# A change to a kernel

A Trainium2 kernel in raw Bass. Each change is traced through the code before it is run; then its result is given, and at the end why.

## The inputs

From the reference program:

~~~python
D_MODEL = 1024
BATCH = 1
SEQ = 512
DEPTH = 1
N_META = 16
BLOCK = 128
META_PAD = BLOCK - N_META
RET_HEADS = 4
RET_DK = D_MODEL // 8
RET_DV = D_MODEL // 4
DIFF_HEADS = 8
DIFF_HD = D_MODEL // 16
DIFF_VD = 2 * DIFF_HD
CONV_WIDTH = D_MODEL
CONV_K = 3
N_BRANCH = 3
BRANCH_W = D_MODEL
D_FF = 4 * D_MODEL
EPS = 1e-6
NEG_INF = -1e30
IN_WIDTHS = (RET_HEADS * RET_DK, RET_HEADS * RET_DK, RET_HEADS * RET_DV, RET_HEADS * RET_DV,
             2 * DIFF_HEADS * DIFF_HD, 2 * DIFF_HEADS * DIFF_HD, DIFF_HEADS * DIFF_VD,
             CONV_WIDTH, CONV_WIDTH, CONV_WIDTH, N_BRANCH * D_MODEL)
D_IN = sum(IN_WIDTHS)
GRID_W = 64
CTX_LEN = 256
N_HEADS_NA = 8
HEAD_DIM_NA = 64
WIN_H = 8
WIN_W = 16
NA_QCOLS = 16
NA_KCOLS = 32
N_HEADS_MLA = 8
MLA_Q_RANK = 768
MLA_KV_RANK = 256
MLA_NOPE_DIM = 64
MLA_ROPE_DIM = 32
MLA_V_DIM = 64
D_FF_2 = 2816
ROPE_BASE = 10000.0
RMS_EPS = 1e-6
ATTN_QBLOCK = 128
N_MOD = 9
HALF_STEP = 0.5
NA_WIDTH = N_HEADS_NA * HEAD_DIM_NA
def setup_inputs(seed=0):
    out = dict(first_inputs(seed))
    for name, value in second_inputs(seed + 1).items():
        if name != "x":
            out[name + "_2"] = value
    return out
def setup_inputs(seed=0):
    import zlib
    import numpy as np
    out = dict(_drawn_inputs(seed))
    spreads = {}
    factors = {'diff_subln_w': 7.076,
     'norm2_w': 3.551,
     'final_norm_w': 2.859,
     'norm_g_2': 5.271,
     'b_gate_2': 5.153,
     'g_q_lora_2': 8.0,
     'g_kv_lora_2': 8.0,
     'rpb_2': 8.0}
    for name, (base, spread) in spreads.items():
        noise = np.random.default_rng([zlib.crc32(name.encode()), seed]).standard_normal(out[name].shape)
        drawn = base * np.exp(spread * noise) if base else spread * noise
        out[name] = jnp.asarray(drawn.astype(out[name].dtype))
    for name, factor in factors.items():
        out[name] = (out[name] * factor).astype(out[name].dtype)
    return out
~~~

## The kernel

This version passes the check below. Parts that the changes do not touch are left out, as marked.

~~~python
import math
from contextlib import ExitStack
import numpy as np
import concourse.bass as bass
from concourse import mybir
F32 = mybir.dt.float32
F32R = mybir.dt.float32r
ALU = mybir.AluOpType
ACT = mybir.ActivationFunctionType
AX = mybir.AxisListType.X
P = 128
D = 1024
KC = D // P
SEQ = 512
META = 16
T1 = META + SEQ
CTX = 256
T2 = CTX + SEQ
NT = SEQ // P
EPS = 1e-6
NEG = -1e30
TILES = [(0, META)] + [(META + P * t, P) for t in range(NT)]
# ... lines 23 to 30 left out
NA_H, NA_HD = 8, 64
W_QA, W_KA, W_VA, W_CQ, W_CKV, W_KR, W_G2 = 0, 512, 1024, 1536, 2304, 2560, 2592
QR, KVR = 768, 256
NOPE, ROPE, VD = 64, 32, 64
# ... lines 35 to 38 left out
V_STARTS = [0, 64, 128, 192, 256, 320, 384]
NV = len(V_STARTS)
_C = {}
def _layout():
    at = 0
# ... lines 44 to 49 left out
def shape_constants():
# ... lines 51 to 74 left out
    half = 8
# ... lines 76 to 86 left out
class Count:
    def __init__(self, base, *terms):
        self.base, self.terms = base, terms
    def __add__(self, n):
        return Count(self.base + n, *self.terms)
    @property
    def slot(self):
        return self.base % 2
    def value(self, add=0):
        v = self.base + add
        for reg, step in self.terms:
            v = reg * step + v
        return v
    def turns(self):
        return Count(self.base // 2, *((reg, step // 2) for reg, step in self.terms))
# ... lines 102 to 104 left out
def turn(i, base, step):
    return count(base, (i, step))
# ... lines 107 to 109 left out
def val(count):
    return count.value() if isinstance(count, Count) else count
# ... lines 112 to 130 left out
U_NC = U_FA + 48 + 20
NC = 4 + 4 + 2 + 1
U_NA = U_NC + NC
U_LORA = U_NA + 12
# ... lines 135 to 142 left out
GS = [(0, SEQ)]
GM = [(META, SEQ)]
def build(nc, I, out):
    with ExitStack() as ctx:
# ... lines 147 to 151 left out
        def at(name, off, shape, dt=F32):
            return nc.alloc_sbuf_tensor_at(name, [P] + list(shape), dt, offset=base0 + off)
# ... lines 154 to 176 left out
        PH = top[0]
# ... lines 178 to 185 left out
        X = at("x1", PH, [KC, T1])
# ... lines 187 to 253 left out
        XM = KC * SEQ * 4
        XC = KC * CTX * 4
        H2H = at("h2_hi", PH + XM, [KC, SEQ], F32R)
        H2L = at("h2_lo", PH + 2 * XM, [KC, SEQ], F32R)
# ... lines 258 to 266 left out
        EE = E + 16 * T2
# ... lines 268 to 285 left out
        kct = at("ctx_k", EE + 4 * T2, [4, CTX])
# ... lines 287 to 289 left out
        NA_OH = at("na_oT_hi", U2, [4, SEQ], F32R)
        NA_OL = at("na_oT_lo", U2 + 8192, [4, SEQ], F32R)
        L2 = U2 + 16384
        o = L2
        nB = at("na_bias", o, [3, NA_H, 256]); o += 3 * NA_H * 1024
        nqs = [at("na_q0", o, [SEQ]), at("na_q1", E + 4 * T2, [SEQ])]; o += 2048
# ... lines 296 to 305 stand in the diff
        ckvT = at("ckv", o, [2, T2]); o += 8 * T2
        CKH = at("ckv_hi", o, [2, T2], F32R); o += 8 * T2
        CKL = at("ckv_lo", o, [2, T2], F32R); o += 8 * T2
        cqT = at("cq", o, [6, SEQ]); o += 6 * 2048
        CQ = o
# ... lines 311 to 335 left out
        G = [ps(f"unit_acc{s}", 1024) for s in range(2)]
        A = [ps(f"aux{s}", 1024) for s in range(2)]
# ... lines 338 to 375 left out
        ap_lo = sem("ap_lo")
# ... lines 377 to 396 left out
        n_qk = sem("na_qk"); n_log = sem("na_log"); n_exp = sem("na_exp"); n_tr = sem("na_tr"); n_at = sem("na_at")
        n_pv = sem("na_pv"); n_o = sem("na_o_out"); n_vt = sem("na_vt"); n_v = sem("na_v_ready")
        n_tab = sem("na_bias_ready"); n_bias = sem("na_bias_head_ready")
# ... lines 400 to 424 left out
        def ctx_kc(r):
            return 6 if r >= 60 else KC
        def ctx_landed(eng, v):
            s, turns = ctx_slot(v), (v.base - U_CX) // 4
            eng.wait_ge(raw_landed[s], 16 * (turns + 1 + (U_CX // 2 if s < 2 else 0)))
# ... lines 430 to 435 stand in the diff
        block = ctx.enter_context(nc.Block())
        @block.sync
        def _(sp):
            sp.dma_start(const[:, :], I["const"]).then_inc(const_in, 16)
            row = 0
# ... lines 441 to 444 left out
            for t, (q0, n) in enumerate(TILES):
# ... lines 446 to 454 left out
            def load_ada(q, group, piece):
# ... lines 456 to 459 left out
                sp.dma_start(araw[q.slot][:, :, :],
                             I["w_ada_2"][0, r:r + 2 * P, bass.ds(val(group) * ADA_W, ADA_W)].rearrange(
                                 "(k p) n -> p k n", p=P)).then_inc(ada_landed[q.slot], 16)
            def cols(name, at_, n=P, j=None, r0=0, rn=D):
                w = I[name][0] if j is None else I[name][0, j]
                return w[r0:r0 + rn, bass.ds(at_, n)]
# ... lines 466 to 620 left out
        def _(pe):
            def tr(dst, src, k=P, k0=0):
                return pe.transpose(dst, src, ident[k0:k0 + k, k0:k0 + k])
            def unit(u, hi, lo, geo, kc=KC, n=P, ready=None, part=None, ws=None):
                w_hi, w_lo = (wh[u.slot], wl[u.slot]) if ws is None else (wh[ws], wl[ws])
                k0, k1 = part or (0, kc)
                if k0 == 0:
                    pe.wait_ge(lo_split, val(u + 1))
                    pe.wait_ge(evicted[u.slot], val(u.turns() + 1))
                s = u.slot
                for k in range(k0, k1):
                    if ready is not None:
                        pe.wait_ge(ready[0], ready[1] + k + 1)
                    for i, (w, x) in enumerate(((w_hi, hi), (w_hi, lo), (w_lo, hi))):
                        for j, (a, m) in enumerate(geo):
                            last = pe.matmul(G[s][0:n, 512 * j:512 * j + m], w[:, k, 0:n], x[:, k, a:a + m],
                                             start=(k == 0 and i == 0), stop=(k == kc - 1 and i == 2))
                if k1 == kc:
                    last.then_inc(unit_done, 1)
# ... lines 640 to 691 left out
            def retention(h):
# ... lines 693 to 717 left out
                for t, (q0, n) in reversed(QT):
                    dst = A[0][:, (t - 1) * RET_DV:t * RET_DV]
                    for c in range(t, -1, -1):
                        k0, kn = TILES[c]
# ... lines 722 to 753 left out
            def diff_head(i, e, more):
                u = turn(i, U_DIFF + 3 * e, 6)
                dq, dk = dqs[e], dks[e]
                def fill(k, k0, k1):
                    if more:
                        unit(u + 3 + k, HH, HL, G1 if k else GM, part=(k0, k1))
                def cnt(k):
                    return turn(i, k + 4 * e, 8)
                def qk(t):
                    q0, n = TILES[t]
                    if t < 4:
                        pe.wait_ge(d_log, val(cnt(4 - t)))
                    w = q0 + n
                    qa = q0 - META
                    for m in range(2):
                        r = slice(64 * m, 64 * m + 64)
                        last = pe.matmul(A[0][0:n, 512 * m:512 * m + min(w, 512)], dq[r, qa:qa + n],
                                         dk[r, 0:min(w, 512)], start=True, stop=True)
                    if w > 512:
                        for m in range(2):
                            r = slice(64 * m, 64 * m + 64)
                            last = pe.matmul(A[1][0:n, 512 * m:512 * m + w - 512], dq[r, qa:qa + n],
                                             dk[r, 512:w], start=True, stop=True)
                    last.then_inc(d_qk, 1)
                def transpose_p(t):
                    q0, n = TILES[t]
                    pe.wait_ge(d_att, val(cnt(5 - t)))
                    if t < 4:
                        pe.wait_ge(d_at, val(cnt(4 - t)))
                    p = dL[t % 2][0]
                    for c in range(t, 0, -1):
                        tr(A[1][:, 512 + P * (c - 1):512 + P * (c - 1) + n],
                           p[0:n, TILES[c][0]:TILES[c][0] + P], n)
                    tr(meta_pT(t, n), p[0:n, 0:META], n).then_inc(d_tr, 1)
                def pv(t):
                    q0, n = TILES[t]
                    pe.wait_ge(d_at, val(cnt(5 - t)))
                    if t < 4:
                        pe.wait_ge(d_o, val(cnt(4 - t)))
                    for c in range(t, -1, -1):
                        kn = TILES[c][1]
                        last = pe.matmul(A[1][0:n, 256:384], dT[t % 2][0:kn, c, 0:n], dV[0:kn, c, :],
                                         start=(c == t), stop=(c == 0))
                    last.then_inc(d_pv, 1)
                for k in range(2):
                    pe.wait_ge(evicted[(u + k).slot], val((u + k).turns() + 2))
                pe.wait_ge(br_lo, val(turn(i, KC + e, 2)))
# ... lines 801 to 809 left out
                pe.wait_ge(d_v, val(turn(i, 1 + e, 2)))
# ... lines 811 to 825 left out
                pe.wait_ge(d_on, val(turn(i, 1 + e, 2)))
# ... lines 827 to 921 left out
            def swiglu(base, ap0, f0, ctx_sums=None):
# ... lines 923 to 925 left out
                for part in range(2):
# ... lines 927 to 939 left out
                    unit(Count(base + 17 + 24 * part), UH2, UL2, GS)
                    with pe.Fori(1, 4) as i:
                        for e in range(2):
                            unit(Count(base + 16 + e + 24 * part, (i, 2)), UH2, UL2, GS)
                with pe.Fori(0, 6) as n:
                    for e in range(2):
                        unit(Count(base + 48 + e, (n, 2)), H2H, H2L, GS)
                chunkwise(Count(base + 60), UH2, UL2, GS, 6, Count(f0 + 16))
                for n in range(1, KC):
                    unit(Count(base + 60 + n), UH2, UL2, GS, kc=6)
# ... lines 950 to 952 left out
            def na_ctx(k):
                unit(Count(U_NC + k), HCH, HCL, GC, n=QK if k == NC - 1 else P, ready=(ap_lo, 4 * KC))
# ... lines 955 to 965 left out
            def na_pair(i, p, last_pair):
                u = turn(i, U_NA + 3 * p, 6)
                nq, nk = nqs[p], nks[p]
                def fill(k, k0, k1):
                    unit(u + 3 + k, H2H, H2L, GS, n=QK if k == 2 and last_pair else P, part=(k0, k1))
                def token_v(half):
                    for j in (range(5) if half == 0 else range(5, NV + 2)):
                        a = V_STARTS[j] if j < NV else P * (j - NV)
# ... lines 974 to 1039 stand in the diff
                for t in range(NT):
                    last = tr(A[c % 2][:, P * t:P * t + P], nO[:, t, P * c:P * c + P])
                last.then_inc(n_ot, 1)
            unit(Count(U_LORA + 3), H2H, H2L, GS)
            pe.wait_ge(n_lo, 4)
            sum_squares(ss2, G2)
            for k in range(1, 6):
                unit(Count(U_LORA + 3 + k), H2H, H2L, GS)
# ... lines 1048 to 1050 left out
            def mla_ready(u, e, head):
# ... lines 1052 to 1057 left out
                for j in range(6):
                    last = tr(A[1][:, 512 + VD * j:512 + VD * j + VD], mvT[64:P, P * j:P * j + P], 64, 64)
                last.then_inc(k_vt, 1)
            def mla_head(i, e, more):
                u = turn(i, U_MLA + 2 + 4 * e, 8)
                una = u + 2 if more else u
                mq, mk = mqs[e], mks[e]
                def cnt(k):
                    return turn(i, k + NT * e, 2 * NT)
                def fill_q(k0, k1):
                    unit(u, CQH, CQL, GS, kc=6, n=QK, part=(k0, k1))
                def fill_kv(k0, k1):
                    unit(u + 1, CKH, CKL, G2, kc=2, part=(k0, k1))
                def fill_gate(k0, k1):
                    unit(una, H2H, H2L, GS, part=(k0, k1))
                def fill_na(k0, k1):
                    unit(una + 1, NA_OH, NA_OL, GS, kc=4, part=(k0, k1))
                def qk(t):
                    if t:
                        pe.wait_ge(k_exp, val(cnt(t)))
                    for a, m in ((0, 512), (512, T2 - 512)):
                        last = pe.matmul(A[0][:, a:a + m], mq[0:QK, P * t:P * t + P], mk[0:QK, a:a + m],
                                         start=True, stop=True)
                    last.then_inc(k_qk, 1)
                def transpose_p(t):
                    pe.wait_ge(k_exp, val(cnt(t + 1)))
                    if t:
                        pe.wait_ge(k_ad, val(cnt(t)))
                        pe.wait_ge(k_at, val(cnt(t)))
                    if t > 1:
                        pe.wait_ge(k_o, val(cnt(t - 1)))
                    for j in (4, 5):
                        last = tr(A[1][:, P * j:P * j + P], mP[t % 2][:, P * j:P * j + P])
                    last.then_inc(k_tr1, 1)
                    for j in range(4):
                        last = tr(A[1][:, P * j:P * j + P], mP[t % 2][:, P * j:P * j + P])
                    last.then_inc(k_tr, 1)
                def pv(t):
                    pe.wait_ge(k_at, val(cnt(t + 1)))
                    pe.wait_ge(k_ad, val(cnt(min(t + 2, NT))))
                    for j in range(6):
                        last = pe.matmul(A[1][:, 768:768 + VD], mT[t % 2][:, j, :], mV[:, j, :],
                                         start=(j == 0), stop=(j == 5))
                    last.then_inc(k_pv, 1)
                pe.wait_ge(k_q, val(turn(i, 1 + e, 2)))
# ... lines 1103 to 1107 left out
                pe.wait_ge(k_v, val(turn(i, 1 + e, 2)))
# ... lines 1109 to 1138 left out
                pe.wait_ge(k_o, val(cnt(NT - 1)))
# ... lines 1140 to 1181 left out
        def _(act):
            for s in range(2):
                act.sem_inc(evicted[s], 1)
            def split(v, kc=KC, back=1):
                act.drain()
                landed(act, v)
                if v.terms or v.base >= 2:
                    act.wait_ge(unit_done, val(v + (-back)))
                act.activation(wh[v.slot][:, 0:kc, :], raw[v.slot][:, 0:kc, :], ACT.Copy).then_inc(hi_split, 1)
# ... lines 1191 to 1199 left out
            def square_in_turn(chunk, buf, n, i, e):
                act.wait_ge(nrm_add, val(turn(i, nsq[0] - 1 + e, 2)))
                alone(act, act_passed)
                act.activation(buf[(nsq[0] + e) % 2][:, 0:n].unsqueeze(1), chunk, ACT.Square).then_inc(nrm_sq, 1)
            def root(dst, geo, features):
# ... lines 1205 to 1212 left out
                act.activation(v, v, ACT.Exp, scale=-0.5).then_inc(nrm_root, 1)
# ... lines 1214 to 1219 left out
            def token_root(src=TOK[0]):
                act.drain()
                act.wait_ge(tok_used, toks[0])
                act.activation(tok_std[:, 0:NT], src, ACT.Sqrt, bias=eps_col, scale=1.0 / D).then_inc(tok_root, 1)
# ... lines 1224 to 1286 left out
            def diff_head(i, e, more):
                u = turn(i, U_DIFF + 3 * e, 6)
                def cnt(k):
                    return turn(i, k + 4 * e, 8)
# ... lines 1291 to 1293 left out
                def exps(t):
# ... lines 1295 to 1297 left out
                    for m in range(2):
                        p = dL[t % 2][m][0:n, 0:q0 + n]
                        last = act.activation(p, p, ACT.Exp, bias=dnb[0:n, t % 2, m:m + 1], scale=0.125,
                                              accum_out=dsum[0:n, t % 2, m:m + 1])
                    last.then_inc(d_exp, 1)
                def copy_pT(t):
                    q0, n = TILES[t]
                    act.drain()
                    act.wait_ge(d_tr, val(cnt(5 - t)))
                    act.activation(dT[t % 2][0:META, 0, 0:n], meta_pT(t, n), ACT.Copy)
                    act.activation(dT[t % 2][:, 1:t + 1, :],
                                   A[1][:, 512:512 + P * t].rearrange("p (c n) -> p c n", n=P),
                                   ACT.Copy).then_inc(d_at, 1)
                def out_o(t):
                    q0, n = TILES[t]
                    act.drain()
                    act.wait_ge(d_pv, val(cnt(5 - t)))
                    act.activation(dO[:, t - 1, :], A[1][:, 256:384], ACT.Copy)
                    act.activation(dsq[:, :], A[1][:, 256:384], ACT.Square,
                                   accum_out=dss[:, t - 1:t]).then_inc(d_o, 1)
                head = i * 2 + e
                act.drain()
                act.activation(dR[:, :], rel[:, :], ACT.Copy,
                               scale=cst("slope8")[:, bass.ds(head, 1)]).then_inc(d_bias, 1)
# ... lines 1322 to 1341 left out
                act.activation(BH[:, bass.ds(head, 1), :], A[0][:, 0:SEQ].unsqueeze(1), ACT.Copy,
                               scale=small[:, 0:1]).then_inc(d_hi, 1)
# ... lines 1344 to 1353 left out
            with act.Fori(0, KC // 2) as i:
                for e in range(2):
                    u = Count(U_CONV + 3 * e, (i, 6))
                    for k, dst in enumerate((cb, cc)):
# ... lines 1358 to 1360 left out
                        act.activation(like(dst[:, :], geo), acc(G[s], geo), ACT.Copy).then_inc(evicted[s], 1)
# ... lines 1362 to 1364 left out
                    act.activation(BH[:, bass.ds(i * 2 + e, 1), :], cy[:, :].unsqueeze(1), ACT.Copy).then_inc(c_hi, 1)
# ... lines 1366 to 1374 left out
            def ff_up(part):
                with act.Fori(0, 4) as i:
                    for e in range(2):
# ... lines 1378 to 1382 left out
                        act.activation(BH[:, bass.ds(i * 2 + e, 1), :], sqb[1][:, 0:SEQ].unsqueeze(1),
                                       ACT.Copy).then_inc(ff_hi, 1)
# ... lines 1385 to 1389 left out
            for n in range(KC):
# ... lines 1391 to 1395 left out
                act.activation(BH[:, n, :], sqb[1][:, 0:SEQ], ACT.Copy).then_inc(ff_hi, 1)
# ... lines 1397 to 1416 left out
            def ctx_split(v):
# ... lines 1418 to 1422 left out
                act.activation(wh[s][:, 0:kc, :], raw[s][:, 0:kc, :], ACT.Copy).then_inc(hi_split, 1)
# ... lines 1424 to 1428 left out
            def ctx_up(u, n):
# ... lines 1430 to 1434 left out
                act.activation(UCH[:, n, :], tmc[1][:, :], ACT.Copy).then_inc(ff_hi, 1)
# ... lines 1436 to 1459 left out
            def swiglu(base, f0, final, chores=None):
                def up(u, n):
# ... lines 1462 to 1467 left out
                    act.activation(UH2[:, bass.ds(n, 1), :], tm2[1][:, 0:SEQ].unsqueeze(1),
                                   ACT.Copy).then_inc(ff_hi, 1)
                act.wait_ge(ap_lo, nap[0])
# ... lines 1471 to 1481 left out
                for n in range(KC):
# ... lines 1483 to 1487 left out
                    if final:
                        act.activation(YG[:, n, :], Y2[:, n, :], ACT.Copy, scale=resg[2][:, n, 0:1]).then_inc(o_yg, 1)
            def x_rows(part, t):
                if part == 0 and t < NT:
                    act.wait_ge(o_xt, t + 1)
                    act.activation(xrow[t][:, :], A[t % 2][:, :], ACT.Copy).then_inc(o_xc, 1)
# ... lines 1494 to 1504 left out
            def na_ctx(k):
# ... lines 1506 to 1510 left out
                act.activation(dst, acc(G[v.slot], GC, rows), ACT.Copy).then_inc(evicted[v.slot], 1)
# ... lines 1512 to 1521 left out
            for c in range(KC):
                modulate_chunk(1, 3, 0, c, tm2[c % 2][:, 0:SEQ], H2H)
                if c < 6:
                    na_ctx(5 + c)
            def na_project(u, k, p):
# ... lines 1527 to 1529 left out
                act.activation(dst[:, 0:SEQ], acc(G[v.slot], GS), ACT.Copy).then_inc(evicted[v.slot], 1)
                split(v + 2)
            def low_rank_project(k):
                v = Count(U_LORA + k)
                done(v)
                if k < 2:
                    act.activation(ckvT[:, k, CTX:T2], acc(G[v.slot], GS), ACT.Copy).then_inc(evicted[v.slot], 1)
                    act.activation(ckvT[:, k, 0:CTX], ckvc[:, k, :], ACT.Copy)
                else:
                    act.activation(mkr[0:QK, CTX:T2], acc(G[v.slot], GS, QK), ACT.Copy).then_inc(evicted[v.slot], 1)
                    act.drain().then_inc(k_kr, 1)
                split(v + 2)
            def na_pair(i, p, last_pair):
                def project_next(k):
                    if last_pair:
# ... lines 1545 to 1560 stand in the diff
            for i in range(NA_H // 4):
                for p in range(2):
                    na_pair(i, p, (i, p) == (1, 1))
            for c in range(4):
                act.wait_ge(n_ot, c + 1)
                act.activation(NA_OH[:, c, :], A[c % 2][:, 0:SEQ], ACT.Copy).then_inc(n_hi, 1)
# ... lines 1567 to 1574 left out
            for k in range(6):
                u = Count(U_LORA + 3 + k)
                done(u)
                act.activation(cqT[:, k, :], acc(G[u.slot], GS), ACT.Copy).then_inc(evicted[u.slot], 1)
                split(u + 2)
                if k == 0:
                    act.wait_ge(ap_lo, nap[0])
# ... lines 1582 to 1585 left out
            def mla_q(u, e, kc):
                done(u)
                act.activation(mqs[e][0:QK, :], acc(G[u.slot], GS, QK), ACT.Copy).then_inc(evicted[u.slot], 1)
                split(u + 2, kc)
            def mla_kv(u, e, kc):
                done(u)
                s = u.slot
                act.activation(two(mks[e][:, :], T2 // 2)[0:NOPE], acc(G[s], G2, NOPE), ACT.Copy)
                act.activation(two(mvT[:, :], T2 // 2)[NOPE:P], acc(G[s], G2, P, NOPE), ACT.Copy).then_inc(evicted[s], 1)
                split(u + 2, kc)
            def mla_head(i, e, more):
# ... lines 1597 to 1599 left out
                def exps(t):
                    b = t % 2
                    act.drain()
                    act.wait_ge(k_log, val(turn(i, t + 1 + NT * e, 2 * NT)))
                    act.activation(mP[b][:, :], A[0][:, 0:T2], ACT.Exp, bias=mst[:, b, 1:2], scale=QK ** -0.5,
                                   accum_out=mst[:, b, 2:3]).then_inc(k_exp, 1)
                exps(0)
                for t in range(NT):
                    if t < NT - 1:
                        exps(t + 1)
                    act.wait_ge(k_tr, val(turn(i, t + 1 + NT * e, 2 * NT)))
                    act.activation(mT[t % 2][:, 0:4, :], A[1][:, 0:512].rearrange("p (c n) -> p c n", n=P),
                                   ACT.Copy).then_inc(k_at, 1)
# ... lines 1613 to 1620 left out
                act.activation(sgn[:, :], acc(G[una.slot], GS), ACT.Sigmoid,
                               bias=col_b[:, bass.ds(i * 2 + (48 + e), 1)]).then_inc(evicted[una.slot], 1)
# ... lines 1623 to 1631 left out
            for c in range(4):
                act.wait_ge(k_ot, c + 1)
                act.activation(ML_OH[:, c, :], A[c % 2][:, 0:SEQ], ACT.Copy).then_inc(k_hi, 1)
            def mla_merge(u, n, kc):
                split(u + 2)
                done(u)
                act.activation(sgl[:, :], acc(G[u.slot], GS), ACT.Sigmoid,
                               bias=col_b[:, bass.ds(n + (48 + KC), 1)]).then_inc(evicted[u.slot], 1)
                split(u + 3, kc)
                act.wait_ge(mg_add, val(turn(n, KC + 1, 1)))
                act.activation(MH2[:, bass.ds(n, 1), :], tm2[0][:, 0:SEQ].unsqueeze(1), ACT.Copy).then_inc(mg_hi, 1)
# ... lines 1643 to 1645 left out
            for n in range(KC):
# ... lines 1647 to 1649 left out
                act.activation(Y2[:, n, :], acc(G[u.slot], GS), ACT.Copy).then_inc(evicted[u.slot], 1)
# ... lines 1651 to 1656 left out
            for c in range(KC):
                modulate_chunk(2, 6, 0, c, tm2[c % 2][:, 0:SEQ], H2H)
# ... lines 1659 to 1661 left out
        def _(pool):
# ... lines 1663 to 1669 left out
            pool.wait_ge(ctx_out, KC)
            pool.memset(YC[:, :, :], 0.0).then_inc(y_zero, 1)
            pool.wait_ge(x2_out, KC)
            pool.memset(Y2[:, :, :], 0.0).then_inc(y_zero, 1)
            pool.memset(rpbT[:, :, :], 0.0).then_inc(rpb_zero, 1)
            pool.wait_ge(n_tab, 1)
# ... lines 1676 to 1683 stand in the diff
            pool.memset(Y2[:, :, :], 0.0).then_inc(y_zero, 1)
        @block.vector
        def _(dve):
            def split(v, kc=KC):
                dve.wait_ge(hi_split, val(v + 1))
                s = v.slot
                dve.tensor_tensor(wl[s][:, 0:kc, :], raw[s][:, 0:kc, :], wh[s][:, 0:kc, :].bitcast(F32),
                                  ALU.subtract).then_inc(lo_split, 1)
# ... lines 1692 to 1695 left out
            def add_square(dst, buf, n, first):
# ... lines 1697 to 1702 left out
                else:
                    dve.tensor_tensor(dst, dst, b, ALU.add).then_inc(nrm_add, 1)
            def add_in_turn(dst, buf, n, i, e):
                dve.drain()
                dve.wait_ge(nrm_sq, val(turn(i, nsq[0] + 1 + e, 2)))
                dve.tensor_tensor(dst, dst, buf[(nsq[0] + e) % 2][:, 0:n], ALU.add).then_inc(nrm_add, 1)
# ... lines 1709 to 1713 left out
            def token_add(dst, buf, c):
                toks[0] += 1
                if c < KC - 1:
# ... lines 1717 to 1720 left out
                    else:
                        dve.tensor_tensor(dst, dst, buf[c % 2][:, 0:SEQ], ALU.add).then_inc(tok_used, 1)
            def token_rooted():
# ... lines 1724 to 1726 left out
                dve.reciprocal(tok_rstd[:, 0:NT], tok_std[:, 0:NT]).then_inc(tok_rec, 1)
                dve.wait_ge(tok_row, trows[0])
            def scaled(chunks, bufs, hi, lo, scale):
                n0 = nap[0]
                def low(c):
                    dve.wait_ge(ap_hi, n0 + c + 1)
                    dve.tensor_tensor(lo(c), bufs(c), hi(c).bitcast(F32), ALU.subtract).then_inc(ap_lo, 1)
                for c in range(chunks):
                    if c >= 2:
                        dve.drain()
                    scale(c, bufs(c)).then_inc(ap_tmp, 1)
# ... lines 1738 to 1749 left out
            dve.reciprocal(row_rstd[:, 0:5], row_sum[:, 0:5]).then_inc(row_rec, 1)
            split(Count(0))
            dve.wait_ge(row_up, 1)
            def x_low(c):
                nap[0] += 1
                dve.wait_ge(ap_hi, nap[0])
                dve.tensor_tensor(HL[:, c, :], tmp[c % 2][:, :], HH[:, c, :].bitcast(F32), ALU.subtract).then_inc(ap_lo, 1)
# ... lines 1757 to 1772 left out
            dve.tensor_reduce(small[:, 2:4], lam_p[:, :, :], AX, ALU.add).then_inc(lam_dve, 1)
# ... lines 1774 to 1779 left out
            with dve.Fori(0, RET_H) as h:
# ... lines 1781 to 1802 left out
                dve.tensor_scalar(rvar[:, :], bag[:, :, 1], EPS, None, ALU.add).then_inc(r_var, 1)
# ... lines 1804 to 1816 left out
                for half in range(2):
                    dve.wait_ge(r_hi, val(Count(half + 1, (h, 2))))
                    dve.tensor_tensor(BL[:, bass.ds(h * 2 + half, 1), :], tmp[half][:, 0:SEQ].unsqueeze(1),
                                      BH[:, bass.ds(h * 2 + half, 1), :].bitcast(F32), ALU.subtract).then_inc(br_lo, 1)
# ... lines 1821 to 1876 left out
            def diff_head(i, e, more):
                u = turn(i, U_DIFF + 3 * e, 6)
                def cnt(k):
                    return turn(i, k + 4 * e, 8)
                def logits(t):
                    q0, n = TILES[t]
                    w, b = q0 + n, t % 2
                    r0 = T1 - P - q0
                    w1 = min(w, 512)
                    dve.drain()
                    if t == 4:
                        dve.wait_ge(d_bias, val(turn(i, 1 + e, 2)))
                    dve.wait_ge(d_qk, val(cnt(5 - t)))
                    alone(dve, dve_passed)
                    for m in range(2):
                        dve.tensor_tensor_reduce(dL[b][m][0:n, 0:w1], A[0][0:n, 512 * m:512 * m + w1],
                                                 dR[0:n, r0:r0 + w1], 1.0, 3 * NEG * 1e7, ALU.add, ALU.max,
                                                 dmax[0:n, 0, m:m + 1])
                    if w > 512:
                        dve.drain()
                        for m in range(2):
                            dve.tensor_tensor_reduce(dL[b][m][0:n, 512:w], A[1][0:n, 512 * m:512 * m + w - 512],
                                                     dR[0:n, r0 + 512:r0 + w], 1.0, dmax[0:n, 0, m:m + 1],
                                                     ALU.add, ALU.max, dmax[0:n, 1, m:m + 1])
                    dve.drain()
                    dve.tensor_scalar(dnb[0:n, b, :], dmax[0:n, 1 if w > 512 else 0, :], -0.125, None,
                                      ALU.mult).then_inc(d_log, 1)
# ... lines 1904 to 2030 left out
            def low_part(c, t, hi, lo):
                nap[0] += 1
                dve.wait_ge(ap_hi, nap[0])
                dve.tensor_tensor(lo[:, c, :], t, hi[:, c, :].bitcast(F32), ALU.subtract).then_inc(ap_lo, 1)
            def ff_down(part, final):
                for n in range(KC):
# ... lines 2037 to 2039 left out
                    dve.tensor_tensor(x, acc(G[u.slot], GS), x, ALU.add).then_inc(evicted[u.slot], 1)
# ... lines 2041 to 2082 left out
            def ctx_down(u, n, final):
                for e in range(2):
# ... lines 2085 to 2087 left out
                    dve.tensor_tensor(y, acc(G[v.slot], GC), y, ALU.add).then_inc(evicted[v.slot], 1)
# ... lines 2089 to 2120 left out
            def residual_chunk(i, e, c, y, x, r, out_sem):
# ... lines 2122 to 2124 left out
                dve.tensor_tensor(x[:, c, :], x[:, c, :], y[:, c, :], ALU.add).then_inc(out_sem, 1)
# ... lines 2126 to 2128 left out
            def swiglu(base, f0, final, chores=None):
# ... lines 2130 to 2141 left out
                def down(u, n, last):
                    done(u)
                    y = Y2[:, bass.ds(n, 1), :]
                    dve.tensor_tensor(y, acc(G[u.slot], GS).unsqueeze(1), y, ALU.add).then_inc(evicted[u.slot], 1)
# ... lines 2146 to 2160 left out
            def ctx_chores(part, n):
# ... lines 2162 to 2170 left out
                else:
# ... lines 2172 to 2177 left out
                    for b in (2 * n, 2 * n + 1):
                        t = rpbT[:, :, b + 1:b + 32]
                        dve.drain()
                        dve.scalar_tensor_tensor(out=t, in0=rpbG[:, :, :], scalar=cst("onehot8")[:, b:b + 1],
                                                 in1=t, op0=ALU.mult, op1=ALU.add)
# ... lines 2183 to 2195 left out
            for c in range(KC + 1):
                if c:
                    low_part(c - 1, tm2[(c - 1) % 2][:, 0:SEQ], H2H, H2L)
                if c < KC:
                    scale_part(c, tm2[c % 2][:, 0:SEQ], X2, ROW[1])
                if 1 <= c < 7:
# ... lines 2202 to 2278 stand in the diff
                                  ALU.subtract).then_inc(n_lo, 1)
            for k in range(2):
                add_square(ss2[:, :], tm2, T2, k == 0)
            rooted()
            scaled(2, lambda c: tm2[c % 2][:, :], lambda c: CKH[:, c, :], lambda c: CKL[:, c, :],
                   lambda c, b: dve.scalar_tensor_tensor(out=b, in0=ckvT[:, c, :], scalar=col_b[:, 70 + c:71 + c],
                                                         in1=rs2[:, :], op0=ALU.mult, op1=ALU.mult))
            for k in range(6):
                split(Count(U_LORA + 5 + k))
                add_square(ss2[:, 0:SEQ], tm2, SEQ, k == 0)
            dve.wait_ge(rope_in, 16)
            R = slice(NOPE, QK)
            def rotate(x, n):
# ... lines 2292 to 2296 left out
                return dve.tensor_tensor(x, x, mqr[R, :], ALU.add)
# ... lines 2298 to 2305 left out
            def mla_ready(i, e, parity):
                rotate(mqs[parity][R, :], turn(i, 2 + e, 2)).then_inc(k_q, 1)
                dve.wait_ge(k_vt, val(turn(i, 1 + e, 2)))
                dve.tensor_copy(mV[:, :, :], A[1][:, 512:896].rearrange("p (c n) -> p c n", n=VD)).then_inc(k_v, 1)
            def mla_head(i, e, more):
                u = turn(i, U_MLA + 2 + 4 * e, 8)
                una = u + 2 if more else u
                kg, ko = (KC, 4) if isinstance(i, int) else (6, 2)
                def cnt(t):
                    return turn(i, t + 1 + NT * e, 2 * NT)
                def row_max(t):
                    b = t % 2
                    dve.drain()
                    dve.wait_ge(k_qk, val(cnt(t)))
# ... lines 2320 to 2322 left out
                def copy_pT(t):
                    dve.wait_ge(k_tr1, val(cnt(t)))
                    dve.tensor_copy(mT[t % 2][:, 4:6, :], A[1][:, 512:768].rearrange("p (c n) -> p c n", n=P)).then_inc(
                        k_ad, 1)
                    dve.reciprocal(mst[:, t % 2, 3:4], mst[:, t % 2, 2:3])
                    dve.drain()
                def out_o(t):
                    dve.wait_ge(k_pv, val(cnt(t)))
                    at_ = i * 128 + VD * e
                    dve.tensor_scalar(mO[:, t, bass.ds(at_, VD)], A[1][:, 768:768 + VD], mst[:, t % 2, 3:4], None,
                                      ALU.mult).then_inc(k_o, 1)
# ... lines 2334 to 2370 left out
            def mla_merge(u, n, kc):
# ... lines 2372 to 2380 left out
                dve.tensor_tensor(tm2[0][:, CTX:SEQ].unsqueeze(1), tm2[1][:, CTX:SEQ].unsqueeze(1), NG[1][:, c, 0:CTX],
                                  ALU.add).then_inc(mg_add, 1)
                split(u + 3, kc)
                dve.drain()
                dve.wait_ge(mg_hi, val(turn(n, KC + 1, 1)))
# ... lines 2386 to 2402 left out
            dve.reciprocal(tok_rstd[:, 0:NT], tok_std[:, 0:NT]).then_inc(tok_rec, 1)
            dve.drain()
            for t in range(NT):
                dve.wait_ge(o_tr, t + 1)
                dve.scalar_tensor_tensor(out=orow[t][:, :], in0=OUT[t][:, :], scalar=tok_rstd[:, t:t + 1],
                                         in1=xrow[t][:, :], op0=ALU.mult, op1=ALU.add).then_inc(o_cp, 1)
# ... lines 2409 to 2429 left out
~~~

## The check

Each version is built for the chip and then run in the instruction-level simulator with its race detector on. The run must end, and the outputs must be finite and agree with the reference within bounds. A version can fail by a data race, a semaphore race, a deadlock, NaN or inf, wrong values, a read of memory that it has not written, or a refusal by the build. The simulator fills memory that was never written with NaN and refuses most reads of bytes that still belong to an earlier tile.

## Change 1, to the kernel above

~~~diff
--- before.py
+++ after.py
@@ -296,10 +296,10 @@
         nks = [at("na_k0", o, [T2]), at("na_k1", E, [T2])]; o += 4 * T2
         nvT = at("na_vT", o, [T2]); o += 4 * T2
         nV = at("na_v", o, [NV + 2, P]); o += 512 * (NV + 2)
-        nP = [at(f"na_p{s}", o + s * 2048, [SEQ]) for s in range(2)]; o += 4096
-        nT = [at(f"na_pT{s}", o + s * 2048, [4, P]) for s in range(2)]; o += 4096
+        nP = at("na_p", o, [2, SEQ]); o += 4096
+        nT = at("na_pT", o, [2, 4, P]); o += 4096
         nO = at("na_o", o, [NT, NA_H * NA_HD]); o += NT * 2048
-        nst = at("na_stat", o, [2, 8]); o += 64
+        nst = at("na_stat", o, [8, 2]); o += 64
         nBs = [at(f"na_bias_head{s}", EE + 7936 + s * 3072, [3, 256]) for s in range(2)]
         assert o <= E
         o = L2
@@ -430,6 +430,7 @@
         NSQ = {}
         for k, chunks in enumerate((8, 8, 8, 8, 8, 2, 6)):
             NSQ[k + 1] = NSQ.get(k, 0) + chunks
+        NA_OUT = G[0][:, 512:512 + P]
         TOK = [t[:, 1016:1016 + NT] for t in (A[1], G[0])]
         OUT = [A[0], A[1], G[1], G[0]]
         ROW = [A[0][:, 512 * k:512 * k + SEQ] for k in range(2)]
@@ -974,66 +975,72 @@
                         b = j if half == 0 else j - 5
                         last = tr(A[1][:, P * b:P * b + P], nvT[:, a:a + P] if j < NV else vct[:, 2 * i + p, a:a + P])
                     last.then_inc(n_vt, 1)
-                def at_(s):
-                    return turn(i, s + 8 * p, 16)
-                def qk(s):
-                    e, t = divmod(s, NT)
-                    if s >= 2:
-                        pe.wait_ge(n_exp, val(at_(s - 1)))
-                    r = slice(64 * e, 64 * e + 64)
+                def at_(t):
+                    return turn(i, t + NT * p, 2 * NT)
+                def qk(t):
                     a = NA_START[t]
-                    q = nq[r, P * t:P * t + P]
-                    b = 512 * (s % 2)
-                    pe.matmul(A[0][:, b:b + 256], q, nk[r, a:a + 256], start=True, stop=True)
-                    pe.matmul(A[0][:, b + 256:b + 512], q, kct[r, 2 * i + p, :], start=True, stop=True).then_inc(n_qk, 1)
-                def transpose_p(s):
-                    pe.wait_ge(n_exp, val(at_(s + 1)))
-                    if s:
-                        pe.wait_ge(n_at, val(at_(s)))
-                    for j in range(4):
-                        last = tr(A[1][:, P * j:P * j + P], nP[s % 2][:, P * j:P * j + P])
+                    for b, k, k0 in ((0, nk, a), (256, kct[:, 2 * i + p, :], 0)):
+                        for e in range(2):
+                            r = slice(64 * e, 64 * e + 64)
+                            last = pe.matmul(A[0][:, 512 * e + b:512 * e + b + 256], nq[r, P * t:P * t + P],
+                                             k[r, k0:k0 + 256], start=True, stop=True)
+                    last.then_inc(n_qk, 1)
+                def transpose_p(t):
+                    pe.wait_ge(n_exp, val(at_(t + 1)))
+                    if t:
+                        pe.wait_ge(n_at, val(at_(t)))
+                    for e in range(2):
+                        for j in range(4):
+                            last = tr(A[1][:, 512 * e + P * j:512 * e + P * j + P], nP[:, e, P * j:P * j + P])
                     last.then_inc(n_tr, 1)
-                def pv(s):
-                    e, t = divmod(s, NT)
-                    pe.wait_ge(n_at, val(at_(s + 1)))
-                    if s:
-                        pe.wait_ge(n_o, val(at_(s + 1)))
+                def pv(t):
+                    pe.wait_ge(n_at, val(at_(t + 1)))
+                    pe.wait_ge(n_o, val(at_(t) + 1))
                     v0 = NA_START[t] // 64
-                    for j, v in enumerate((v0, v0 + 2, NV, NV + 1)):
-                        last = pe.matmul(A[1][:, 512:512 + NA_HD], nT[s % 2][:, j, :], nV[:, v, 64 * e:64 * e + 64],
-                                         start=(j == 0), stop=(j == 3))
+                    for e in range(2):
+                        for j, v in enumerate((v0, v0 + 2, NV, NV + 1)):
+                            last = pe.matmul(NA_OUT[:, 64 * e:64 * e + 64], nT[:, e, j, :],
+                                             nV[:, v, 64 * e:64 * e + 64],
+                                             start=(e == 0 and j == 0), stop=(e == 1 and j == 3))
                     last.then_inc(n_pv, 1)
                 for k in range(2):
                     pe.wait_ge(evicted[(u + k).slot], val((u + k).turns() + 2))
                 qk(0)
-                qk(1)
+                fill(0, 0, 2)
                 pe.wait_ge(evicted[u.slot], val((u + 2).turns() + 2))
-                pe.wait_ge(n_o, val(at_(0) + 1))
                 token_v(0)
-                fill(0, 0, 2)
+                fill(0, 2, 4)
                 pe.wait_ge(n_v, val(turn(i, 1 + 2 * p, 4)))
                 token_v(1)
-                fill(0, 2, 4)
+                fill(0, 4, 7)
                 pe.wait_ge(n_v, val(turn(i, 2 + 2 * p, 4)))
-                pieces = ((0, 4, 6), (0, 6, 8), (1, 0, 2), (1, 2, 4), (1, 4, 6), (1, 6, 8), (2, 0, 2), (2, 2, 5))
-                for s in range(8):
-                    transpose_p(s)
-                    if s:
-                        pv(s - 1)
-                    if s < 6:
-                        qk(s + 2)
-                    fill(*pieces[s])
-                pv(7)
+                transpose_p(0)
+                qk(1)
+                fill(0, 7, 8)
+                fill(1, 0, 1)
+                pv(0)
+                fill(1, 1, 3)
+                transpose_p(1)
+                qk(2)
+                fill(1, 3, 5)
+                pv(1)
+                fill(1, 5, 7)
+                transpose_p(2)
+                qk(3)
+                fill(1, 7, 8)
+                fill(2, 0, 1)
+                pv(2)
+                fill(2, 1, 3)
+                transpose_p(3)
+                fill(2, 3, 5)
+                pv(3)
                 fill(2, 5, 8)
-            for c in range(KC):
-                for k in range(2):
-                    unit(Count(U_NA + k), H2H, H2L, GS, ready=None if k else (ap_lo, 5 * KC),
-                         part=(c, c + 1))
-            unit(Count(U_NA + 2), H2H, H2L, GS)
+            for k in range(3):
+                unit(Count(U_NA + k), H2H, H2L, GS, ready=None if k else (ap_lo, 5 * KC))
             for i in range(NA_H // 4):
                 for p in range(2):
                     na_pair(i, p, (i, p) == (1, 1))
-            pe.wait_ge(n_o, 32 + 1)
+            pe.wait_ge(n_o, 16 + 1)
             for c in range(4):
                 if c >= 2:
                     pe.wait_ge(n_lo, val(c - 1))
@@ -1545,16 +1552,26 @@
                         low_rank_project(k)
                     else:
                         na_project(turn(i, U_NA + 3 * p + 3, 6), k, 1 - p)
-                for s in range(8):
+                if i == 0 and p == 0:
+                    act.wait_ge(n_tab, 1)
+                for half, (c, n) in enumerate(((0, 5), (5, 4))):
+                    act.wait_ge(n_vt, val(turn(i, half + 1 + 2 * p, 4)))
+                    act.activation(nV[:, c:c + n, :], A[1][:, 0:P * n].rearrange("p (c n) -> p c n", n=P),
+                                   ACT.Copy).then_inc(n_v, 1)
+                for t in range(NT):
                     act.drain()
-                    act.wait_ge(n_log, val(turn(i, s + 1 + 8 * p, 16)))
-                    b = s % 2
-                    act.activation(nP[b][:, 0:256], nP[b][:, 0:256], ACT.Exp, bias=nst[:, b, 3:4], scale=0.125,
-                                   accum_out=nst[:, b, 4:5])
-                    act.activation(nP[b][:, 256:512], A[0][:, 512 * b + 256:512 * b + 512], ACT.Exp,
-                                   bias=nst[:, b, 3:4], scale=0.125, accum_out=nst[:, b, 5:6]).then_inc(n_exp, 1)
-                    if s in (4, 7):
-                        project_next(s // 5)
+                    act.wait_ge(n_log, val(turn(i, t + 1 + NT * p, 2 * NT)))
+                    for e in range(2):
+                        act.activation(nP[:, e, 0:256], nP[:, e, 0:256], ACT.Exp, bias=nst[:, 3, e:e + 1],
+                                       scale=0.125, accum_out=nst[:, 4, e:e + 1])
+                        last = act.activation(nP[:, e, 256:512], A[0][:, 512 * e + 256:512 * e + 512], ACT.Exp,
+                                              bias=nst[:, 3, e:e + 1], scale=0.125, accum_out=nst[:, 5, e:e + 1])
+                    last.then_inc(n_exp, 1)
+                    act.wait_ge(n_tr, val(turn(i, t + 1 + NT * p, 2 * NT)))
+                    act.activation(nT[:, :, :, :], A[1][:, :].rearrange("p (e c n) -> p e c n", e=2, n=P),
+                                   ACT.Copy).then_inc(n_at, 1)
+                    if t in (1, 3):
+                        project_next(t // 2)
                 project_next(2)
             for k in range(3):
                 na_project(Count(U_NA), k, 0)
@@ -1676,8 +1693,8 @@
             for e in range(2):
                 pool.tensor_copy(nBs[e][:, :, :], nB[:, :, e, :]).then_inc(n_bias, 1)
             with pool.Fori(0, NA_H // 2 - 1) as p:
+                pool.wait_ge(n_log, val(Count(NT, (p, NT))))
                 for e in range(2):
-                    pool.wait_ge(n_log, val(Count(4 * e + 4, (p, 8))))
                     pool.tensor_copy(nBs[e][:, :, :], nB[:, :, bass.ds(p * 2 + (2 + e), 1), :].rearrange(
                         "p k a n -> p k (a n)")).then_inc(n_bias, 1)
             pool.wait_ge(x2_out, 3 * KC)
@@ -2202,77 +2219,63 @@
                     split(Count(U_NC + 6 + c))
             dve.drain()
             for kind, off in enumerate((16, 8, 0)):
-                dve.tensor_tensor(
+                table = dve.tensor_tensor(
                     nB[:, kind, :, :].rearrange("p h (a r) -> p h a r", r=GRID_H),
                     rpbT[:, :, off:off + 32].rearrange("p (h r) a -> p h a r", r=GRID_H),
                     cst("window")[:, 32 * kind:32 * kind + 32].unsqueeze(1).unsqueeze(3).to_broadcast(
                         [P, NA_H, 32, GRID_H]), ALU.add)
+                if kind < 2:
+                    split(Count(U_NA + kind + 2))
+            table.then_inc(n_tab, 1)
+            dve.memset(nst[:, :, :], 0.0)
             dve.drain()
-            dve.memset(nst[:, :, :], 0.0).then_inc(n_tab, 1)
-            dve.drain()
-            for k in range(3):
-                split(Count(U_NA + k + 2))
             def na_pair(i, p):
                 u = turn(i, U_NA + 3 * p, 6)
-                for half in range(2):
-                    dve.drain()
-                    dve.wait_ge(n_vt, val(turn(i, half + 1 + 2 * p, 4)))
-                    if half == 0:
-                        dve.tensor_copy(nV[:, 0:5, :], A[1][:, 0:640].rearrange("p (c n) -> p c n", n=P)).then_inc(
-                            n_v, 1)
-                    else:
-                        dve.tensor_copy(nV[:, 5:9, :], A[1][:, 0:512].rearrange("p (c n) -> p c n", n=P)).then_inc(
-                            n_v, 1)
-                def cnt(k):
-                    return turn(i, k + 8 * p, 16)
-                def logits(s):
-                    e, t = divmod(s, NT)
-                    b = s % 2
+                def cnt(t):
+                    return turn(i, t + NT * p, 2 * NT)
+                def logits(t):
                     kind = (0, 1, 1, 2)[t]
                     dve.drain()
                     if t == 0:
-                        dve.wait_ge(n_bias, val(turn(i, 2 * p + e + 1, 4)))
-                    dve.wait_ge(n_qk, val(cnt(s + 1)))
+                        dve.wait_ge(n_bias, val(turn(i, 2 * p + 2, 4)))
+                    dve.wait_ge(n_qk, val(cnt(t + 1)))
                     alone(dve, dve_passed)
-                    dve.tensor_tensor_reduce(nP[b][:, 0:256], A[0][:, 512 * b:512 * b + 256],
-                                             nBs[e][:, kind, :],
-                                             1.0, 3 * NEG * 1e7, ALU.add, ALU.max, nst[:, b, 0:1])
-                    dve.tensor_reduce(nst[:, b, 1:2], A[0][:, 512 * b + 256:512 * b + 512], AX, ALU.max)
+                    for e in range(2):
+                        dve.tensor_tensor_reduce(nP[:, e, 0:256], A[0][:, 512 * e:512 * e + 256], nBs[e][:, kind, :],
+                                                 1.0, 3 * NEG * 1e7, ALU.add, ALU.max, nst[:, 0, e:e + 1])
+                        dve.tensor_reduce(nst[:, 1, e:e + 1], A[0][:, 512 * e + 256:512 * e + 512], AX, ALU.max)
                     dve.drain()
-                    dve.tensor_tensor(nst[:, b, 2:3], nst[:, b, 0:1], nst[:, b, 1:2], ALU.max)
+                    dve.tensor_tensor(nst[:, 2, :], nst[:, 0, :], nst[:, 1, :], ALU.max)
                     dve.drain()
-                    dve.tensor_scalar(nst[:, b, 3:4], nst[:, b, 2:3], -0.125, None, ALU.mult).then_inc(n_log, 1)
-                def copy_pT(s):
-                    b = s % 2
-                    dve.wait_ge(n_tr, val(cnt(s + 1)))
-                    dve.tensor_copy(nT[b][:, :, :], A[1][:, 0:512].rearrange("p (c n) -> p c n", n=P)).then_inc(
-                        n_at, 1)
-                    dve.tensor_tensor(nst[:, b, 6:7], nst[:, b, 4:5], nst[:, b, 5:6], ALU.add)
+                    dve.tensor_scalar(nst[:, 3, :], nst[:, 2, :], -0.125, None, ALU.mult).then_inc(n_log, 1)
+                def reciprocals(t):
+                    dve.wait_ge(n_exp, val(cnt(t + 1)))
+                    dve.tensor_tensor(nst[:, 6, :], nst[:, 4, :], nst[:, 5, :], ALU.add)
                     dve.drain()
-                    dve.reciprocal(nst[:, b, 7:8], nst[:, b, 6:7])
+                    dve.reciprocal(nst[:, 7, :], nst[:, 6, :])
+                def out_o(t):
                     dve.drain()
-                def out_o(s):
-                    e, t = divmod(s, NT)
-                    dve.wait_ge(n_pv, val(cnt(s + 1)))
-                    dve.tensor_scalar(nO[:, t, bass.ds(i * 256 + (2 * p + e) * NA_HD, NA_HD)],
-                                      A[1][:, 512:512 + NA_HD], nst[:, s % 2, 7:8], None, ALU.mult).then_inc(n_o, 1)
+                    dve.wait_ge(n_pv, val(cnt(t + 1)))
+                    at_ = i * 256 + 2 * p * NA_HD
+                    dve.tensor_tensor(nO[:, t, at_:at_ + P].rearrange("p (e n) -> p e n", e=2),
+                                      NA_OUT.rearrange("p (e n) -> p e n", e=2),
+                                      nst[:, 7, :].unsqueeze(2).to_broadcast([P, 2, NA_HD]), ALU.mult).then_inc(n_o, 1)
                 logits(0)
-                logits(1)
-                for s in range(8):
-                    copy_pT(s)
-                    if s:
-                        out_o(s - 1)
-                    if s < 6:
-                        logits(s + 2)
-                    if s in (3, 6):
-                        split(u + 4 + s // 3)
-                out_o(7)
-                split(u + 7)
+                split(u + 4)
+                for t in range(NT):
+                    reciprocals(t)
+                    if t < NT - 1:
+                        logits(t + 1)
+                    out_o(t)
+                    if t == 1:
+                        split(u + 5)
+                split(u + 6)
                 dve.drain()
             dve.drain().then_inc(n_o, 1)
             for i in range(NA_H // 4):
                 for p in range(2):
                     na_pair(i, p)
+            split(Count(U_LORA + 4))
             for c in range(4):
                 dve.wait_ge(n_hi, c + 1)
                 dve.tensor_tensor(NA_OL[:, c, :], A[c % 2][:, 0:SEQ], NA_OH[:, c, :].bitcast(F32),
~~~

### Trace

1. Hunks in order.
   - Layout: `nP` becomes one [2, SEQ] buffer, `nT` one [2, 4, P], `nst` [8, 2]; offsets are unchanged.
   - `NA_OUT` names G[0] columns 512 to 639.
   - PE: steps go from 8 (head, block) to 4 blocks holding both heads. Scores use A[0], transposes all of A[1], outputs NA_OUT. Fills are re-cut and the first two units are no longer interleaved.
   - ACT: takes over the `nV` and `nT` copies and adds a wait on `n_tab`.
   - Pool: one `n_log` wait per pair.
   - DVE: splits move, `n_tab` moves to the last table op, and `reciprocals` and a broadcast `out_o` appear.

2. Sizes. `nP` is 2*512*4 = 4096 bytes, `nT` is 2*4*128*4 = 4096, and `nst` is 64. Nothing grows.

3. Does NA_OUT meet the unit accumulators? `unit` writes `G[s][0:n, 512 * j:...]`, and the units filled here use GS, a single piece, so they stay in bank 0 of G[0]. NA_OUT is bank 1. DVE reading bank 1 while PE writes or ACT evicts bank 0 is no collision, since the Trainium skill ties collisions to one bank and quadrant.

4. Flags in `pv`. `start=(e == 0 and j == 0)` clears the bank's bits and writes columns 0 to 63. At e=1, j=0, columns 64 to 127 have clear bits and are overwritten; j=1..3 accumulate. The PSUM page states exactly this rule for disjoint columns, so the sums are right.

5. Flags and row tiles in `qk`. The order is bank 0 (rows 0-63), bank 1 (rows 64-127), bank 0, bank 1. Each bank is written by one row tile only. Each matmul is complete with start and stop, and a later start clears bits, not data. The values survive.

6. A[0] reuse. qk(1) follows `transpose_p(0)`, which waits `n_exp` >= 1. ACT reached that after `n_log` 1, so both DVE's and ACT's reads are over. Across pairs, transpose_p(3) waits 4, then the next qk(0) runs.

7. `nP` is now single. May logits(1) overwrite it while PE transposes block 0? DVE waits `n_qk` >= 2, raised by qk(1)'s last matmul, issued after transpose_p(0). The skill says matmuls complete in program order, so the transposes are over. logits(0) of the next pair waits for its qk(0), which comes after transpose_p(3). ACT's half is written after `n_log`, hence later still.

8. `nT` is single too. ACT writes block t after `n_tr` t+1. PE issues pv(0) before transpose_p(1), pv(1) before transpose_p(2), pv(2) before transpose_p(3), and pv(3) before the next pair. The old readers are finished.

9. A[1]. token_v(0) fills columns 0 to 639; ACT copies them and raises `n_v`; PE waits 1, then 2, before the next writes. transpose_p(t) waits `n_at` t, and the pair's last read is covered by pv(3)'s `n_at` 4. The removed `n_o` wait guarded DVE reads of A[1], which no longer happen in this loop. For the first pair, PE has already waited `ap_lo` through the modulation and the evictions of the first three units.

10. `nst`. ACT writes rows 4 and 5 at t+1 only after `n_log` t+2, and DVE raises that after reciprocals(t) and a drain. Row 7 is read in out_o(t), behind a drain, before reciprocals(t+1). Row 3 is rewritten after DVE itself waited `n_exp` t+1.

11. NA_OUT reuse. `n_o` starts at 1. pv(t) waits at_(t)+1: 1, 2, 3, 4, then 5 for pair 1. The total is 17, matching `pe.wait_ge(n_o, 16 + 1)`. out_o(0) follows logits(1), which needs qk(1), issued before pv(0): no cycle.

12. Split order. ACT splits U_NA+2, +3, +4, then u+5, u+6, u+7 per pair. DVE does +2 and +3 in the table loop, then u+4, u+5, u+6 per pair. That gives 4..15, then U_LORA+4 = U_NA+16. There is no gap or repeat.

13. Do these splits close a cycle?
    - Start: DVE's split U_NA+2 needs unit U_NA done. That unit's lo split came at c=6 at the latest (U_NC+12 = U_NA+1). Unit U_NA+2 needs kind 0's split; fill(0,0,2) needs kind 1's.
    - Middle: fill(1,0,1) needs split u+4, done after logits(0). ACT evicts unit u+3 and splits u+5 at t=1, with unit u+3 finished by fill(0,7,8) before pv(0). DVE's split u+5 follows out_o(1), and pv(1) is before fill(2,0,1).
    - End: split u+6 needs ACT at t=3 and unit u+4, finished by fill(1,7,8). The next pair's first fill then proceeds.
    - Last pair: `project_next(2)` splits U_LORA+4 after fill(2,5,8). It runs through.

14. Fill coverage: 0-2-4-7-8; 0-1-3-5-7-8; 0-1-3-5-8. Each unit reaches kc=8 once.

15. Pool. The waits are 4, 8, 12. At `n_log` 4 all of pair 0's bias reads are done, then both heads are copied. DVE waits `n_bias` 2, 4, 6, 8 from 2+6 increments.

16. `n_tab` on the kind-2 op. Are kinds 0 and 1 covered? The DVE queue is strict FIFO, and the increment fires on a later instruction's completion. The removed drain protected nothing that Pool reads besides `nB`. The `nst` memset after it is drained before DVE uses it, and ACT touches `nst` only after `n_log`.

17. Could the earlier split let ACT write `nvT` while table kinds 1 and 2 still read `rpbT`? Unit U_NA+2 now needs only kind 0. The address of `rpbT` is left out, so an overlap is not shown. Pool overwriting `nBs` after `n_tab` stays ordered. The `nV` copy has its own `n_tab` wait.

18. Low-rank aliasing: `ckvT` occupies L2 to L2+6144, inside `nB`. ACT writes it in the last pair after `n_log`, which DVE raised after `n_bias` 8, so Pool's reads are finished.

19. Legality. `out_o` has one PSUM input and an SBUF operand broadcast with step 0, shapes [P, 2, 64] throughout. The ACT copy of A[1] views 1024 columns as [2, 4, 128], matching `nT`. `at_` is a Python integer because `i` comes from `range`.

20. Weighing: no printed line yields a fault. The riskiest new access is the single `nP` rewritten by logits(t+1), closed by `dve.wait_ge(n_qk, val(cnt(t + 1)))` together with the PE order transpose_p(t), qk(t+1). What remains is the unseen placement in step 17 and unseen waits on the recounted semaphores. The forecast is a pass.

Verdict before the run: it passes the check (chance of passing: 82 in 100).

### Result

The version passed the check.

## Why change 1 passed

A near version failed with a data race:

~~~text
RaceCondition: Single-core race (core 0)
WRITE(na_v_189) without proper synchronization with prior op READ(rpb_shifted_177) which is DVE instruction #1605, but this WRITE is only synchronized with DVE instructions through #1604.
Prior Instruction I-18368 : DVE TensorTensor out=[dt.float32@na_bias_183_set+4096:[[6144, 128], [1, 2048]]] in=[dt.float32@rpb_shifted_177_set:[[3072, 128], [384, 8], [1, 32], [48, 8]], dt.float32@const_55_set+344:[[481, 128], [0, 8], [1, 32], [0, 8]]] op=AluOpType.add  update:S[na_bias_ready]++1
[cut]
~~~

From that version to this one:

~~~diff
--- before.py
+++ after.py
@@ -1553,4 +1553,6 @@
                     else:
                         na_project(turn(i, U_NA + 3 * p + 3, 6), k, 1 - p)
+                if i == 0 and p == 0:
+                    act.wait_ge(n_tab, 1)
                 for half, (c, n) in enumerate(((0, 5), (5, 4))):
                     act.wait_ge(n_vt, val(turn(i, half + 1 + 2 * p, 4)))
~~~

The weak place is the first pair's copying into `nV`. The message shows `na_v` racing with a read of `rpb_shifted`; their addresses are left out, but the checker's message implies that they share bytes. The old kernel had DVE do both the table reads and the `nV` copies, with drains between. Now ACT copies.

Without `act.wait_ge(n_tab, 1)`, ACT waits only for `n_vt` 1 and 2 before these copies. PE raises them in `token_v(0)` and `token_v(1)`, after `fill(0, 0, 2)`. That fill is unit U_NA+3 and waits for `lo_split` U_NA+4, which the loop's `split(Count(U_NA + kind + 2))` supplies at kind 1. The kind-2 table op comes after it. This fits the message: the write is ordered only through DVE #1604, while the read is #1605, whose output offset 4096 is the third table and which carries `update:S[na_bias_ready]++1`.

The deciding rule, from the message, is that a write needs synchronization with the prior read of those bytes. `table.then_inc(n_tab, 1)` sits on that last reader, so ACT's wait orders every later `nV` copy behind it. The Trainium skill's account of engines running independently, ordered only by semaphores, makes the near version's hazard real on a chip too (not run).

The single `nP` and `nT` hold through `n_qk` and `n_tr`, with PE order.

The trace in hindsight. The outcome rests on steps 7 to 13 for the reused buffers and the split order, and on one sentence of step 17, "The `nV` copy has its own `n_tab` wait", for the most fragile place. That step aimed its overlap question at `nvT` rather than `nV`, and did not trace that `n_vt` 1 reaches DVE only through the kind-1 split. The closing step ranked `nP` as the riskiest access; the near run points to `nV` over `rpbT`. Step 17 depended on the left-out address of `rpbT`; the clean run reports no race there, which settles that doubt for the simulator only.

To carry over. When a copy moves from the engine that last read an overlapping buffer to another engine, trace its semaphore chain to the exact last reader: a chain ending one instruction earlier leaves a race that a wait on that reader's own increment closes.
